# A change to a kernel

A Trainium2 kernel in raw Bass. Each change is traced through the code before it is run; then its result is given, and at the end why.

## The inputs

From the reference program:

~~~python
D_MODEL = 1024
BATCH = 1
SEQ = 1024
DEPTH = 2
DEC_BATCH = 8
DEC_SEQ = 4
PAST_LEN = 1024
PAGE_SIZE = 128
N_MIXERS = 2
N_META = 16
EPS = 1e-6
NEG_INF = -1e30
N_HEADS = 16
HEAD_DIM = D_MODEL // N_HEADS
N_KV_HEADS = 4
GROUP = N_HEADS // N_KV_HEADS
ATT_WIDTH = N_HEADS * HEAD_DIM
KV_WIDTH = N_KV_HEADS * HEAD_DIM
WINDOW = 128
ATT_BLOCK = 128
N_BUCKETS = 32
MAX_DISTANCE = 128
M_PROJ_FACTOR = 2
M_INNER = M_PROJ_FACTOR * D_MODEL
M_HEADS = 4
M_HEAD_DIM = M_INNER // M_HEADS
CONV_WIDTH = 4
MLSTM_CHUNK = 64
kernel_name = 'hybrid_swa_mlstm_meta_decode_step'
~~~

The reference program's inputs, by name, type and shape:

~~~text
x_prompt: float32 [1, 1024, 1024]
x_sample: float32 [8, 4, 1024]
cache_swa_k: float32 [1, 8, 128, 4, 64]
cache_swa_v: float32 [1, 8, 128, 4, 64]
cache_swa_meta_k: float32 [1, 8, 16, 4, 64]
cache_swa_meta_v: float32 [1, 8, 16, 4, 64]
state_mlstm_c: float32 [1, 8, 4, 512, 512]
state_mlstm_n: float32 [1, 8, 4, 512]
state_mlstm_m: float32 [1, 8, 4]
state_mlstm_conv: float32 [1, 8, 3, 2048]
meta_tokens: float32 [16, 1024]
rel_bias: float32 [32, 16]
norm_w: float32 [2, 1024]
swa_w_in: float32 [1, 1024, 2560]
swa_q_norm: float32 [1, 64]
swa_k_norm: float32 [1, 64]
swa_sinks: float32 [1, 16]
swa_w_out: float32 [1, 1024, 1024]
mlstm_w_in: float32 [1, 1024, 6144]
mlstm_conv_w: float32 [1, 4, 2048]
mlstm_conv_b: float32 [1, 2048]
mlstm_wq: float32 [1, 4, 512, 512]
mlstm_wk: float32 [1, 4, 512, 512]
mlstm_wv: float32 [1, 4, 512, 512]
mlstm_w_gates: float32 [1, 6144, 8]
mlstm_b_gates: float32 [1, 8]
mlstm_head_norm: float32 [1, 2048]
mlstm_skip: float32 [1, 2048]
mlstm_w_out: float32 [1, 2048, 1024]
~~~

## The kernel

This version passes the check below. Parts that the changes do not touch are left out, as marked.

~~~python
import numpy as np
import concourse.bass as bass
from concourse import mybir
F32 = mybir.dt.float32
F32R = mybir.dt.float32r
ALU = mybir.AluOpType
ACT = mybir.ActivationFunctionType
AX = mybir.AxisListType
D = 1024
SEQ = 1024
DECB = 8
DECT = 4
META = 16
NH = 16
HD = 64
KVH = 4
# ... lines 17 to 23 left out
NEG = -1e30
P = 128
NPR = META + SEQ
NSM = DECB * DECT
T = NPR + NSM
GRP = 358
TP = 3 * GRP
KT = D // P
NBLK = SEQ // WIN
# ... lines 33 to 37 left out
ICOL = 1 + NPR + DECB * (DECT + 1)
SR = 3 * NSM
GSTR = T // 4
class Idx:
    def __init__(self, a, g=0, U=0):
        self.a, self.g, self.U = a, g, U
    @property
    def v(self):
        return self.a + self.g * self.U if self.U else self.a
    def __add__(self, k):
        return Idx(self.a + k, self.g, self.U)
    def div(self, k):
        assert self.U % k == 0
        return self.a // k + self.g * (self.U // k) if self.U else self.a // k
    def mod(self, k):
        assert self.U % k == 0
        return self.a % k
# ... lines 55 to 57 left out
def due(n):
    n = n.v if isinstance(n, Idx) else n
    return max(n, 0) if isinstance(n, int) else n
def wait_apart(eng, sem, n):
    n = n.v if isinstance(n, Idx) else n
    if not isinstance(n, int):
# ... lines 64 to 82 left out
def build(nc, a, o):
    sems = {}
    sem_suffix = ['']
    def sem(name):
        if name not in sems:
            sems[name] = nc.alloc_semaphore(name + sem_suffix[0])
        return sems[name]
    BASE = 1152
    def sb(name, shape, off, dt=F32):
        assert BASE + off + 4 * int(np.prod(shape[1:])) <= 229368, name
        return nc.alloc_sbuf_tensor_at("sb_" + name, shape, dt, offset=BASE + off)
# ... lines 94 to 98 left out
    def const(name, shape):
        n = 4 * int(np.prod(shape[1:]))
        t = sb(name, shape, cur[0])
# ... lines 102 to 115 left out
    relb = const("relb", [NBK + 1, NH])
    onehot_at = cur[0]
    onehot = const("onehot", [NBK + 1, RROW])
    rtab = const("rtab", [NH, RROW])
    sinkc = const("sinkc", [NH, 1])
    sinkv = const("sinkv", [P, 1])
    headsel = const("headsel", [NH, P])
    wg = const("wg", [P, 12, 2 * MH])
    brow = const("brow", [P, 1])
    WB = 8704
    assert cur[0] <= WB
    NSLOT = 3
    SLOT = KT * P * 4
    wraw = [sb(f"wraw{i}", [P, KT * P], WB + i * SLOT) for i in range(NSLOT)]
    whi = [sb(f"whi{i}", [P, KT * P], WB + (NSLOT + i) * SLOT, F32R) for i in range(NSLOT)]
    wlo = [sb(f"wlo{i}", [P, KT * P], WB + (2 * NSLOT + i) * SLOT, F32R) for i in range(NSLOT)]
    BIG = WB + 3 * NSLOT * SLOT
    TB = -(-4 * TP // 32) * 32
    def tiles(name, n, first, dt=F32):
        return sb(name, [P, n, TB // 4], BIG + first * TB, dt)[:, :, 0:TP]
    hh, hl = tiles("hh", KT, 0, F32R), tiles("hl", KT, KT, F32R)
# ... lines 137 to 139 left out
    M0 = BIG + 28 * TB
    xtok = [sb(f"xtok{i}", [P, D], M0 + i * 4 * D) for i in range(3)]
# ... lines 142 to 144 left out
    RB = 223872
    rbn = sb("rbn", [P, TP], RB)
    at = [BIG]
    def abuf(name, shape):
        t = sb(name, shape, at[0])
# ... lines 150 to 155 stand in the diff
    probm = [abuf(f"probm{i}", [P, 64]) for i in range(2)]
# ... lines 157 to 163 stand in the diff
    def sbuf2(name, shape):
        t = sb(name, shape, S0[0])
        S0[0] += -(-4 * int(np.prod(shape[1:])) // 32) * 32
        return t
    ktok = sbuf2("ktok", [P, 3, 256])
    sinkb = sbuf2("sinkb", [P, NH])
    nsink = sbuf2("nsink", [P, NH])
# ... lines 171 to 177 left out
    qsb = [sbuf2(f"qsb{i}", [64, KVH, 32]) for i in range(2)]
    ktb = [sbuf2(f"ktb{i}", [64, KVH, SKEYS]) for i in range(2)]
    biasS = sbuf2("biasS", [P, SKEYS])
    probS = [sb(f"probS{i}", [P, SKEYS], BIG + 15 * TB + 608 * i) for i in range(2)]
    pts = [sb(f"pts{i}", [P, 3, P], BIG + 15 * TB + 1216 + 1536 * i) for i in range(2)]
    sstat = sbuf2("sstat", [P, 2, 6])
    obS = [sbuf2(f"obS{i}", [P, 64]) for i in range(2)]
    ogS = sbuf2("ogS", [P, KT, NSM])
    probM = sb("probM", [META, NH, META], BIG + 17408)
    assert S0[0] <= RB
    probMT = sb("probMT", [META, NH, META], BIG + 17408 + 4352)
    oh = tiles("oh", KT, 28, F32R)
    ol = tiles("ol", KT, 18, F32R)
    xres = [tiles(f"xres{i}", 1, 16 + i) for i in range(2)]
    acc, acc1 = tiles("acc", 1, 26), tiles("acc1", 1, 27)
    PARTS = [slice(0, 2 * GRP), slice(2 * GRP, TP)]
    h1h, h1l = tiles("h1h", KT, 0, F32R), tiles("h1l", KT, 8, F32R)
    xmh, xml = tiles("xmh", 4, 16, F32R), tiles("xml", 4, 20, F32R)
    xch, xcl = tiles("xch", 4, 24, F32R), tiles("xcl", 4, 28, F32R)
# ... lines 197 to 199 left out
    X0 = BIG + 39 * TB
    XPR = CW - 1 + NPR
    xr = [sb(f"xr{i}", [P, XPR + DECB * (CW - 1 + DECT) + 1], X0 + 4416 * i) for i in range(2)]
    assert X0 + 2 * 4416 <= RB
    cstate = sb("cstate", [P, 16, DECB * (CW - 1)], onehot_at)
    ctail = sb("ctail", [P, 16, 27], onehot_at + 1536)
    crow = sb("crow", [DECB * (CW - 1), INNER], BIG + 31 * TB)
    x1T = tiles("x1T", KT, 0)
    uh, ul = tiles("uh", 4, 8, F32R), tiles("ul", 4, 12, F32R)
    R0 = [BIG + 16 * TB]
    def rbuf(name, shape, dt=F32):
        t = sb(name, shape, R0[0], dt)
# ... lines 212 to 232 left out
    orow = sb("orow", [27, INNER], R0[0])
# ... lines 234 to 239 left out
    abc = rbuf("abc", [P, NPR])
    rss = rbuf("rss", [P, SR])
    ROWS = R0[0]
    rown = [sb(f"row{i}", [(MH, MH, MH, MH, MH, 2 * MH, P)[i], ICOL], ROWS + 4352 * i if i < 6 else RSUM) for i in range(7)]
# ... lines 244 to 263 left out
    assert R0[0] <= BIG + 32 * TB and ROWS + 6 * 4352 <= BIG + 32 * TB
    R0[0] = BIG + 32 * TB
    ytok = [sb(f"ytok{i}", [P, D], R0[0] + 4096 * i) for i in range(2)]
    cst = rbuf("cst", [P, 4, MD])
    ybuf = [sb(f"ybuf{i}", [P, NBLK, P], kv0 + 4096 * i) for i in range(2)]
# ... lines 269 to 276 left out
    qz = sb("qz", [P, DECB * (4 * NSM + DECT)], onehot_at)
# ... lines 278 to 291 left out
    rel_d = scratch("rel", [NH * HREL])
# ... lines 293 to 297 left out
    def split_hi(act, n, used):
        q = n.mod(NSLOT)
        act.wait_ge(sem(f"w_loaded{q}"), due(16 * n.div(NSLOT) + 16))
        act.wait_ge(sem("ps_full"), due(used))
        act.activation(whi[q][:, :], wraw[q][:, :], ACT.Copy).then_inc(sem("w_hi"), 1)
    def split_lo(dve, n):
        q = n.mod(NSLOT)
# ... lines 305 to 311 stand in the diff
        H = whi[q][:, :].rearrange("p (k m) -> p k m", k=k)
        L = wlo[q][:, :].rearrange("p (k m) -> p k m", k=k)
        for kk in range(k):
            if made is not None:
                pe.wait_ge(sem("rms_lo"), made + kk + 1)
            for i, (w, x) in enumerate(((H, ah), (H, al), (L, ah))):
                for g in groups:
# ... lines 319 to 324 stand in the diff
            last.then_inc(sem("ps_full"), 1)
    def v3(t):
        return t.rearrange("p (g c) -> p g c", g=3)
    LOG_EXP = "natural_log_exp_and_others"
    def norm_high(act, src, high, l, k):
        act.activation(high, src, ACT.Copy, scale=normw[:, l, k:k + 1]).then_inc(sem("rms_hi"), 1)
# ... lines 331 to 341 left out
    def norm_root(act, l):
        act.preload_act_table_set(LOG_EXP)
        for g in range(3):
            act.wait_ge(sem("norm_mm"), 3 * l + g + 1)
            act.activation(rbn[:, g * GRP:(g + 1) * GRP], pm[g % 2][:, 0:GRP], ACT.Ln, bias=epsc[:, 0:1], scale=1.0 / D)\
# ... lines 347 to 358 left out
    def hn_pe(pe, m, g):
# ... lines 360 to 362 left out
        pe.wait_ge(sem("hn_ln"), due(seq - 1))
# ... lines 364 to 366 left out
    def hn_act(act, m):
        r = rb[m.mod(2)]
        act.preload_act_table_set(LOG_EXP)
        act.wait_ge(sem("hn_done"), due(m + (-1)))
        for g in range(3):
            act.wait_ge(sem("hn_grp"), due(3 * m.v + g + 1))
            act.activation(r[:, 0, g * GRP:(g + 1) * GRP], pm[(3 * m.mod(2) + g) % 2][:, 0:GRP], ACT.Ln,
                           bias=epsc[:, 0:1], scale=1.0 / HD).then_inc(sem("hn_ln"), 1)
        act.wait_ge(sem("hn_ln"), due(3 * m.v + 3))
        act.activation(r[:, 0, :], r[:, 0, :], ACT.Exp, scale=-0.5).then_inc(sem("hn_rs"), 1)
    def hn_dve(dve, m):
        dve.wait_ge(sem("hn_rs"), due(m + 1))
        t = kqv[:, m.v, :]
        dve.scalar_tensor_tensor(t, t, qkw[:, (0 if m.v < 2 else 1):(1 if m.v < 2 else 2)], rb[m.mod(2)][:, 0, :],
                                 ALU.mult, ALU.mult).then_inc(sem("hn_done"), 1)
    S_BANK = [ps[0][:, 0, :], ps[0][:, 1, :], ps[1][:, 0, :], ps[1][:, 1, :]]
    T_BANK = [ps[0][:, 2, :], ps[1][:, 2, :]]
    UNITS = NBLK * KVH
    def keys_of(kv, f):
        return kqv[:, 0:2, 0:NPR] if kv % 2 == f else ksw[:, :, :]
    def att_scores(pe, s):
        kv, blk = s.mod(4), s.div(4)
        first = isinstance(blk, int) and blk == 0
# ... lines 390 to 402 left out
    def att_softmax_dve(dve, s):
        kv, q = s.mod(4), s.mod(4)
# ... lines 405 to 407 left out
        for j in range(2):
            last = dve.scalar_tensor_tensor(prob[q][:, 2 * j:2 * j + 2, :], ps[j][:, 0:2, 0:KEYS], HD ** -0.5,
                                            bias[:, 4 * kv + 2 * j:4 * kv + 2 * j + 2, :], ALU.mult, ALU.add)
            last.then_inc(sem("biased"), 1)
        dve.wait_ge(sem("biased"), due(2 * s.v + 2))
        dve.sem_inc(sem("s_read"), 1)
# ... lines 414 to 420 left out
    def att_exp(act, s):
        q = s.mod(4)
        act.wait_ge(sem("a_done"), due(s + 1))
        for g in range(4):
            act.activation(prob[q][:, g, :], prob[q][:, g, :], ACT.Exp, bias=stat[:, q, 1, g:g + 1],
# ... lines 426 to 462 left out
    def att_values(pe, s):
        kv, q, blk = s.mod(4), s.mod(2), s.div(4)
        def chunk(c):
            for f in range(2):
                last = pe.matmul(pm[q][64 * f:64 * f + 64, 0:256], vtok[:, blk + c, 64 * kv:64 * kv + 64],
# ... lines 468 to 479 left out
        kv, q, blk = s.mod(4), s.mod(2), s.div(4)
# ... lines 481 to 486 left out
        kv, q, blk = s.mod(4), s.mod(2), s.div(4)
# ... lines 488 to 491 left out
        kv, q, blk = s.mod(4), s.mod(2), s.div(4)
# ... lines 493 to 509 left out
    HF = [(H % 2, slice(64 * (H % 2), 64 * (H % 2) + 64)) for H in range(NH)]
    def v16(t):
        return t.rearrange("p (h k) -> p h k", h=NH)
    mstat = stat[0:META, :, :, :].rearrange("p a b c -> p (a b c)")
    def meta_pe(pe):
        pe.wait_ge(sem("o_lo"), UNITS)
        for H in range(NH):
# ... lines 517 to 520 left out
    def meta_turn(pe):
        pe.wait_ge(sem("m_norm"), 1)
        for H in range(NH):
            last = pe.transpose(ps[0][0:META, 2, 16 * H:16 * H + 16], probM[:, H, :], ident[0:META, 0:META])
        last.then_inc(sem("m_turned"), 1)
    def meta_values(pe):
        pe.wait_ge(sem("m_tcopied"), 1)
        for H in range(NH):
            kv, r = H // 4, HF[H][1]
            last = pe.matmul(ps[1][r, 2, 16 * (H // 2):16 * (H // 2) + 16], vtok[0:META, 0, 64 * kv:64 * kv + 64],
                             probMT[:, H, :], start=True, stop=True, skip_group_check=True)
        last.then_inc(sem("m_out"), 1)
    def meta_dve(dve):
        dve.wait_ge(sem("m_scores"), 1)
        for f in range(2):
            mm = dve.scalar_tensor_tensor(
                probM[:, :, :].rearrange("p (j f) k -> p j f k", f=2)[:, :, f, :],
                pm[f][0:META, 0:P].rearrange("p (j k) -> p j k", k=META), HD ** -0.5,
                bias[0:META, :, P:P + META].rearrange("p (j f) k -> p j f k", f=2)[:, :, f, :],
# ... lines 540 to 542 left out
        dve.tensor_reduce(mstat[:, 0:16], probM[:, :, :], AX.X, ALU.max).then_inc(sem("m_v"), 1)
# ... lines 544 to 547 left out
        dve.tensor_tensor(probM[:, :, :], probM[:, :, :],
                          mstat[:, 0:16].rearrange("p (h a) -> p h a", a=1).to_broadcast([META, NH, META]),
                          ALU.subtract).then_inc(sem("m_v"), 1)
        dve.wait_ge(sem("m_exp"), 1)
        dve.tensor_reduce(mstat[:, 32:48], probM[:, :, :], AX.X, ALU.add).then_inc(sem("m_v"), 1)
# ... lines 553 to 557 left out
        dve.tensor_tensor(probM[:, :, :], probM[:, :, :],
                          mstat[:, 32:48].rearrange("p (h a) -> p h a", a=1).to_broadcast([META, NH, META]),
                          ALU.mult).then_inc(sem("m_norm"), 1)
        dve.wait_ge(sem("m_turned"), 1)
        dve.tensor_copy(probMT[:, :, :], v16(ps[0][0:META, 2, 0:256])).then_inc(sem("m_tcopied"), 1)
# ... lines 563 to 570 left out
    def meta_act(act):
        act.wait_ge(sem("m_v"), 5)
        act.activation(mstat[:, 16:32], mstat[:, 16:32], ACT.Exp)
        act.activation(probM[:, :, :], probM[:, :, :], ACT.Exp).then_inc(sem("m_exp"), 1)
# ... lines 575 to 585 left out
    def samp_queries_dve(dve, b):
        q = b.mod(2)
        dve.wait_ge(sem("sa_scores"), due(b + (-1)))
        c = bass.ds(NPR + b.v * DECT, DECT)
        for f in range(2):
            r = slice(64 * f, 64 * f + 64)
            for kv in range(KVH):
# ... lines 593 to 597 left out
    def samp_turn_keys(pe, b):
# ... lines 599 to 602 left out
        for kv in range(KVH):
            pe.transpose(ps[0][0:64, 2, kv * P:(kv + 1) * P], kc[q][:, 64 * kv:64 * kv + 64], ident[:, :])
        for kv in range(KVH):
# ... lines 606 to 608 left out
    def samp_keys_act(act, b):
# ... lines 610 to 612 left out
        act.activation(ktb[q][:, :, META:META + WIN], ps[0][0:64, 2, :].rearrange("d (h k) -> d h k", h=KVH), ACT.Copy)
        act.activation(ktb[q][:, :, 0:META], pm[q][0:64, 404:468].rearrange("d (h k) -> d h k", h=KVH), ACT.Copy)\
            .then_inc(sem("sa_keys"), 1)
    def samp_scores(pe, b):
# ... lines 617 to 620 left out
        for kv in range(KVH):
# ... lines 622 to 635 left out
    def samp_exp(act, b):
# ... lines 637 to 639 left out
        act.activation(probS[q][:, :], probS[q][:, :], ACT.Exp, bias=st[:, 1:2], accum_out=st[:, 2:3])
        act.activation(st[:, 3:4], sinks[:, 0:1], ACT.Exp, bias=st[:, 1:2]).then_inc(sem("sa_exp"), 1)
# ... lines 642 to 656 left out
    def samp_values(pe, b):
# ... lines 658 to 660 left out
        for kv in range(KVH):
# ... lines 662 to 681 left out
    def samp_gate(dve, b):
        q = b.mod(2)
        dve.wait_ge(sem("sa_ot"), due(b + 1))
        for f in range(2):
            r = slice(64 * f, 64 * f + 64)
            for kv in range(KVH):
                src = pm[q][0:HD, P + 32 * kv:P + 32 * kv + 16].rearrange("d (a f t) -> d a f t", f=2, t=DECT)[:, :, f, :]
                last = dve.tensor_tensor(ogS[r, 2 * kv:2 * kv + 2, bass.ds(b.v * DECT, DECT)], src,
                                         gate[r, 2 * kv:2 * kv + 2, bass.ds(NPR + b.v * DECT, DECT)], ALU.mult)
        last.then_inc(sem("sa_gated"), 1)
    NS0, NS1 = 20, 16
# ... lines 693 to 727 left out
    def x1_evict(dve, j, part, split=True):
        n, c = NS0 + KT * part + j, PARTS[part]
        x = xres[j % 2][:, 0, c]
        src = ps[j % 2][:, 2 * part:2 * part + 2 - part, 0:GRP]
        dve.wait_ge(sem("ps_full"), n + 1)
# ... lines 733 to 736 left out
        dve.sem_inc(sem(f"ps_free{j % 2}"), 1)
        norm_low(dve, x, h1h[:, j, c], h1l[:, j, c], 1, j, KT + KT * part + j)
        if split:
            split_lo(dve, Idx(n + 3))
    def x1_high(act, j, part):
        n, c = NS0 + KT * part + j, PARTS[part]
# ... lines 743 to 745 left out
    def x1_square(gp, j, part):
# ... lines 747 to 749 left out
        if j == 0:
            gp.tensor_tensor(acc[:, 0, c], x, x, ALU.mult).then_inc(sem("x1_sq"), 1)
            gp.sem_inc(sem("x1_add"), 1)
# ... lines 753 to 757 left out
    def x1_load(sp, j, part):
        m, c = KT * part + j, PARTS[part]
        n = NS0 + 3 + m
        if n < NS0 + NS1:
            t = (n - NS0) % KT
            slot_load(sp, Idx(n), w_out0[:, :, t * P:(t + 1) * P], KT)
        else:
            slot_load(sp, Idx(n), *p1_source(0, n - NS0 - NS1))
# ... lines 766 to 774 left out
    def x1_spill(sp, m):
        j, c = m % KT, PARTS[m // KT]
        sp.wait_ge(sem("x1_done"), m + 1)
        sp.dma_start(x1T_d[j][:, c], xres[j % 2][:, 0, c]).then_inc(sem(f"x1_out{j % 2}"), 16)
    TURNS = [(10, 0, META)] + [(10, META + P * i, P) for i in range(NBLK)] + [(10, NPR, NSM)] \
        + [(0, 0, META), (0, META + P * (NBLK - 1), P), (0, NPR, NSM)]
# ... lines 781 to 788 stand in the diff
                last = pe.transpose(turn_place(n)[0:r, j * P:(j + 1) * P], kqv[:, t + j, c:c + r], ident[:, :])
            last.then_inc(sem("tk_turned"), 1)
# ... lines 791 to 803 stand in the diff
    def turned_all(eng):
        eng.wait_ge(sem("tk_copied0"), (len(TURNS) + 1) // 2)
        eng.wait_ge(sem("tk_copied1"), len(TURNS) // 2)
    L1S, L1T = NS0 + NS1, NS0 + NS1
    HS, HT = 18, 24
    w_in1 = a["mlstm_w_in"][0].rearrange("(k p) n -> p k n", p=P)
# ... lines 810 to 818 left out
    def p1_source(h, j):
        F = dense(h)
# ... lines 821 to 831 left out
    def tile_of(h, j):
        F = dense(h)
        return j if j < F else F + 2 * (j - F)
    def p1_sp(sp, h):
        for j in range(HS):
            if isinstance(h, int) and h == 0 and j < 3:
# ... lines 838 to 840 left out
            if j == 6:
                sp.wait_ge(sem("gate_mm"), 12 * h)
                sp.wait_ge(sem("gate_zero"), 1)
                for i, part in enumerate((2, 0, 1)):
# ... lines 845 to 855 left out
    def p1_gp(gp, h):
        for t in range(4):
# ... lines 858 to 865 left out
            gp.tensor_copy(dst[:, 0:CW - 1], x[:, NPR:XPR])
# ... lines 867 to 869 left out
            gp.tensor_tensor(xml[:, t, 0:NPR], x[:, CW - 1:XPR], xmh[:, t, 0:NPR].bitcast(F32), ALU.subtract)
            gp.tensor_tensor(xml[:, t, NPR:T].rearrange("p (b t) -> p b t", b=DECB), smp(x)[:, :, CW - 1:],
                             xmh[:, t, NPR:T].bitcast(F32).rearrange("p (b t) -> p b t", b=DECB), ALU.subtract)\
# ... lines 873 to 875 left out
    def p1_pe(pe, h):
        F = dense(h)
        for j in range(F + 6):
            n = slot1(h, j)
            if j < F:
                if isinstance(h, int) and h == 0 and j == 0:
                    product(pe, n, tile1(h, j), KT, 0, h1h, h1l, made=2 * KT, mid=lambda kk: norm_mid(pe, 1, acc, kk))
                    gate_init(pe)
                else:
                    product(pe, n, tile1(h, j), KT, 0, h1h, h1l)
                continue
            ah, al = (xmh, xml) if j < F + 2 else (xch, xcl)
# ... lines 888 to 892 left out
            for c in range(2):
                i = 2 * (j - F) + c
                product(pe, n, tile1(h, F + i), 4, c, ah, al)
# ... lines 896 to 899 left out
    def norm_mid(pe, l, total, kk):
        if kk == 5:
            norm_sum(pe, total, l, 0)
            norm_sum(pe, total, l, 1)
        if kk == 7:
# ... lines 905 to 918 left out
    def p1_act(act, h):
# ... lines 920 to 924 left out
        F, last = dense(h), last_head(h)
        for j in range(F + 6):
            t, kind = step_of(h, j)
            K4 = 4 * h + t + 1
            if j < F:
                split_hi(act, slot1(h, j + 3), tile1(h, tile_of(h, j)) + 1)
                if kind == 0:
# ... lines 932 to 937 left out
                    act.activation(xmh[:, t, 0:NPR], x[:, CW - 1:XPR], ACT.Copy)
                    act.activation(xmh[:, t, NPR:T].rearrange("p (b t) -> p b t", b=DECB), smp(x)[:, :, CW - 1:], ACT.Copy)\
# ... lines 940 to 951 left out
            for c in range(2):
# ... lines 953 to 957 left out
                act.wait_ge(sem("ps_full"), due(m + 1))
# ... lines 959 to 970 left out
                act.sem_inc(sem(f"ps_free{c}"), 1)
# ... lines 972 to 979 left out
    def p1_dve(dve, h):
# ... lines 981 to 984 left out
        for j in range(F + 6):
# ... lines 986 to 989 left out
            if j < F:
                x, y = xr[t % 2], xc[t % 2]
                dve.wait_ge(sem("ps_full"), due(tile1(h, j) + 1))
                if kind == 0:
                    dve.wait_ge(sem("xm_lo"), due(4 * h + t - 1))
                    scaled(dve, x[:, CW - 1:CW - 1 + 2 * GRP].rearrange("p (g c) -> p g c", g=2), s, 0, 2)
                    dve.tensor_tensor(x[:, CW - 1 + 2 * GRP:XPR], ps[s][:, 2, 0:NPR - 2 * GRP], rbn[:, 2 * GRP:NPR], ALU.mult)
                    dve.tensor_tensor(smp(x)[:, :, CW - 1:],
                                      ps[s][:, 2, NPR - 2 * GRP:T - 2 * GRP].rearrange("p (b t) -> p b t", b=DECB),
                                      rbn[:, NPR:T].rearrange("p (b t) -> p b t", b=DECB), ALU.mult).then_inc(sem("xm_in"), 1)
                    dve.wait_ge(sem("xm_in"), K4)
                    dve.sem_inc(sem(f"ps_free{s}"), 1)
                elif kind == 1:
# ... lines 1003 to 1007 left out
                    dve.sem_inc(sem(f"ps_free{s}"), 1)
                else:
# ... lines 1010 to 1014 left out
                    dve.sem_inc(sem(f"ps_free{s}"), 1)
            if not (final and j == F + 5):
                split_lo(dve, slot1(h, j + 3))
            if j >= F:
                continue
            if kind == 0:
                dve.wait_ge(sem("ctx"), K4)
                xs, ys = smp(x), y[:, 0, NPR:T].rearrange("p (b t) -> p b t", b=DECB)
                for w in range(CW):
                    cw = convw_h[:, w, t:t + 1]
                    if w == 0:
                        dve.tensor_scalar(y[:, 0, 0:NPR], x[:, w:w + NPR], cw, convb_h[:, t:t + 1], ALU.mult, ALU.add)
                        last = dve.tensor_scalar(ys, xs[:, :, w:w + DECT], cw, convb_h[:, t:t + 1], ALU.mult, ALU.add)
                    else:
                        dve.wait_ge(sem("conv_step"), due(4 * c + w if isinstance(c, int) else 16 * h + 4 * t + w))
                        dve.scalar_tensor_tensor(y[:, 0, 0:NPR], x[:, w:w + NPR], cw, y[:, 0, 0:NPR], ALU.mult, ALU.add)
# ... lines 1031 to 1033 left out
                dve.sem_inc(sem("conv_done"), 1)
                dve.sem_inc(sem("ctx_free"), 1)
# ... lines 1036 to 1049 left out
    S1 = 1 + NPR
# ... lines 1051 to 1055 left out
    def blocks(x):
        return x[:, 1 + META:1 + NPR].rearrange("r (b t) -> r b t", b=NBLK)
# ... lines 1058 to 1063 left out
    def og_pe(pe, i, mid):
# ... lines 1065 to 1070 left out
        for kk in range(KT):
            for t, (w, x) in enumerate(((H, h1h), (H, h1l), (L, h1h))):
                for g in range(3):
                    last = pe.matmul(ps[i % 2][:, g, 0:GRP], w[:, kk, :], x[:, kk, g * GRP:(g + 1) * GRP],
                                     start=(kk == 0 and t == 0), stop=(kk == KT - 1 and t == 2))
            if kk in mid:
                mid[kk]()
# ... lines 1078 to 1102 left out
    def gates_sp(sp):
# ... lines 1104 to 1128 left out
        sp.dma_start(o["prompt_mlstm_m"][0, 0].rearrange("(h a) -> h a", a=1), mm_[:, NPR:NPR + 1]).then_inc(sem("m_out"), 16)
# ... lines 1130 to 1141 left out
        sp.dma_start(abc[:, :], dram(arow_d, 1, [[0, P], [1, NPR]])).then_inc(sem("abc_in"), 16)
# ... lines 1143 to 1150 left out
    def gates_gp(gp):
        steps = [(fi[:, :], 0.0), (msk[:, :], 1.0), (msk[:, 0:2], 0.0), (blocks(msk)[:, :, 0], 0.0),
                 (sfirst(msk), 0.0), (sfirst(msk, 1), 0.0), (rs[:, :], 0.0), (col[:, :, :], 0.0), (qz[:, :], 0.0)]
        for n, (t, v) in enumerate(steps):
            gp.wait_ge(sem("row_zero"), due(n))
            if t.tensor is qz:
# ... lines 1157 to 1159 left out
    def gates_dve(dve):
# ... lines 1161 to 1168 left out
        n = NPR - 3 * GSTR
# ... lines 1170 to 1175 left out
        dve.sem_inc(sem("i_rows"), 1)
# ... lines 1177 to 1182 left out
        done(dve.memset(lf[:, 0:1], NEG))
        done(dve.memset(sfirst(lf), NEG))
# ... lines 1185 to 1189 left out
        last = slice(META, META + P * NBLK + 1, P)
# ... lines 1191 to 1205 left out
        dve.sem_inc(sem("exp_args"), 1)
# ... lines 1207 to 1216 left out
        dve.sem_inc(sem("col_ev"), 1)
# ... lines 1218 to 1224 left out
        dve.sem_inc(sem("col_done"), 1)
        og_evict(dve, 2)
    def gates_act(act):
# ... lines 1228 to 1240 left out
        act.activation(cb[:, :], cb[:, :], ACT.Ln, bias=ones[0:MH, 0:1]).then_inc(sem("f_ln"), 1)
# ... lines 1242 to 1297 left out
    COL0 = [0] + [META + P * i for i in range(NBLK)] + [NPR]
# ... lines 1299 to 1338 left out
    def samp_load(sp, h):
        wait_apart(sp, sem("ul_done"), NCH * h)
        for i, src in enumerate((q_d, ga_d, gb_d)):
            sp.dma_start(smin[:, i, :, :], src[bass.ds(4 * h, 4), :, NPR:T].rearrange("k p t -> p k t")).then_inc(sem("smin"), 16)
        for i, src in enumerate((k_d, v_d)):
            for r in range(3):
                sp.dma_start(kv3[:, i, :, NSM * r:NSM * r + NSM], src[bass.ds(4 * h, 4), :, NPR:T].rearrange("k p t -> p k t"))\
                    .then_inc(sem("smin"), 16)
    def chunk_load(sp, h, c):
        n = ROWN[c]
        first = isinstance(h, int) and h == 0
# ... lines 1350 to 1353 left out
        for i, src in enumerate((q_d, k_d, v_d)):
# ... lines 1355 to 1359 left out
    def chunk_gates(sp, h, c):
        n = ROWN[c]
        first = isinstance(h, int) and h == 0
        if not first or c > 1:
            wait_apart(sp, sem("u_add"), NCH * h + c - 1 if c > 1 else NCH * h)
        for i, src in enumerate((ga_d, gb_d)):
# ... lines 1366 to 1372 left out
    def cell_sp(sp, h):
# ... lines 1374 to 1383 left out
        first = isinstance(h, int) and h == 0
        if not first:
            samp_load(sp, h)
        for c in range(2):
# ... lines 1388 to 1390 left out
            if c == 0 and not first:
                sp.wait_ge(sem("w_done"), NCH * h)
                sp.dma_start(abc[:, :], dram(arow_d, ICOL * h + 1, [[0, P], [1, NPR]])).then_inc(sem("abc_in"), 16)
# ... lines 1394 to 1424 left out
    def cell_gp(gp, h, entry=False):
# ... lines 1426 to 1511 left out
        if isinstance(h, int) and h == 0:
            enter()
            gp.wait_ge(sem("og_full"), 4)
            for n, t in enumerate((uh, ul)):
# ... lines 1516 to 1538 left out
    def cell_pe(pe, h, entry=False):
# ... lines 1540 to 1612 left out
        for c in range(NP):
# ... lines 1614 to 1631 left out
            for i, (w, v) in enumerate(((swh, vh), (swh, vl), (swl, vh))):
# ... lines 1633 to 1640 left out
            for k in range(4):
# ... lines 1642 to 1645 left out
                for i, (w, v) in enumerate(((kh, vh), (kh, vl), (kl, vh))):
# ... lines 1647 to 1661 left out
        def out_part(i, groups, rows=range(4)):
# ... lines 1663 to 1665 left out
            for k in rows:
                for t, (w, x) in enumerate(((H, uh), (H, ul), (L, uh))):
                    for g in groups:
# ... lines 1669 to 1709 left out
    def cell_act(act, h, entry=False):
        def weights(c):
# ... lines 1712 to 1716 left out
            else:
# ... lines 1718 to 1720 left out
                act.activation(wnt[r][:, 0:n], abc[:, COL0[c]:COL0[c] + n], ACT.Exp, bias=hbc[:, 0, c:c + 1])\
# ... lines 1722 to 1724 left out
            act.activation(W[0:m, 0:n], E[0:m, 0:n], ACT.Exp, bias=hcol[0:m, c, 0:1]).then_inc(sem("w_done"), 1)
# ... lines 1726 to 1744 left out
        def norm(c):
# ... lines 1746 to 1749 left out
            act.activation(v, v, ACT.Ln, bias=epsc[0:n, 0:1]).then_inc(sem("h_ln"), 1)
# ... lines 1751 to 1756 left out
            act.activation(hb[r][0:n, :], pm[0][0:n, :], ACT.Identity, scale=x[:, 12:13], bias=x[:, 13:14])\
# ... lines 1758 to 1774 left out
        if isinstance(h, int) and h == 0:
# ... lines 1776 to 1795 left out
    def cell_dve(dve, h, entry=False):
# ... lines 1797 to 1906 left out
        def enter_sums():
# ... lines 1908 to 1916 left out
            dve.sem_inc(sem("small_read"), 1)
        if entry:
            return enter_set, enter_samples, enter_first, enter_sums
        if isinstance(h, int) and h == 0:
# ... lines 1921 to 1930 left out
        for c in range(NP):
# ... lines 1932 to 1955 left out
            dve.sem_inc(sem("small_read"), 1)
# ... lines 1957 to 1978 left out
        if isinstance(h, int) and h == 0:
# ... lines 1980 to 1993 left out
    def final_pe(pe):
# ... lines 1995 to 1999 left out
        for j in range(KT):
            last = pe.transpose(ps[1][0:NSM, j // 4, (j % 4) * P:(j % 4) * P + P], x1T[:, j, NPR:T], ident[:, :])
# ... lines 2002 to 2036 left out
    with nc.Block() as block:
        @block.sync
        def _(sp):
# ... lines 2040 to 2046 left out
            for n in range(3):
                slot_load(sp, Idx(n), w_in0[:, :, in_order[n]:in_order[n] + P], KT)
            sp.wait_ge(sem("xt_ev"), NTT)
            for k in range(KT):
                sp.dma_start(xT_d[k], xT[:, k, :]).then_inc(sem(f"xT_saved{k}"), 16)
            for n in range(3, NS0):
# ... lines 2053 to 2059 stand in the diff
            sp.wait_ge(sem("rel_saved"), 16)
            def bias_load(kv, cols, off, row):
                sp.dma_start(bias[:, 4 * kv:4 * kv + 4, cols],
# ... lines 2063 to 2071 stand in the diff
            for g in range(4):
                sp.dma_start(vbd[META * g:META * g + META, :, 64 * g:64 * g + 64],
                             vtok[0:META, 0, :].rearrange("k (h d) -> k h d", h=KVH)).then_inc(sem("vbd_in"), 16)
            for kv in range(KVH):
                sp.wait_ge(sem("biased"), 2 * kv + 2)
                bias_load(kv, slice(2 * P, KEYS), RBAND + RMETA, 0)
                bias_load(kv, slice(0, P), P - 1, RROW)
            sp.wait_ge(sem("g_attn"), 8)
            for H in range(NH):
# ... lines 2081 to 2090 left out
            sp.dma_start(vnew_d.rearrange("b t c -> (b t) c"), vtok[0:NSM, NBLK + 1, :]).then_inc(sem("vnew"), 16)
# ... lines 2092 to 2094 left out
            for name, tok, last, src in (("k", ktok, 1, knew_d), ("v", vtok, NBLK, vnew_d)):
# ... lines 2096 to 2119 left out
        def _(gp):
# ... lines 2121 to 2123 left out
            gp.wait_ge(sem("g_const"), 3)
            gp.memset(relb[NBK:NBK + 1, :], NEG).then_inc(sem("g_const"), 1)
            gp.wait_ge(sem("xt_ev"), NTT)
            for k in range(4, KT):
                gp.tensor_tensor(xsq[k][:, 0, :], xT[:, k, :], xT[:, k, :], ALU.mult).then_inc(sem("sq_pool"), 1)
# ... lines 2129 to 2138 stand in the diff
            for t in (qsb[0], qsb[1]):
                gp.memset(t[:, :, :], 0.0).then_inc(sem("g_attn"), 1)
            gp.wait_ge(sem("g_attn"), 5)
            gp.memset(biasS[:, :], 0.0).then_inc(sem("g_attn"), 1)
            gp.wait_ge(sem("gate_in"), KT)
            gp.memset(oh[:, :, T:TP].bitcast(F32), 0.0).then_inc(sem("g_attn"), 1)
            gp.memset(ol[:, :, T:TP].bitcast(F32), 0.0).then_inc(sem("g_attn"), 1)
            def att_step(s):
                if not (isinstance(s.v, int) and s.v + 1 >= UNITS):
                    att_scale(gp, s + 1)
                if not (isinstance(s.v, int) and s.v == 0):
# ... lines 2150 to 2158 left out
            gp.sem_inc(sem("sq_sum"), 1)
            gp.wait_ge(sem("ps_full"), L1T)
# ... lines 2161 to 2173 left out
        def _(pe):
# ... lines 2175 to 2179 left out
            pe.matmul(pm[0][0:NH, 160:160 + RROW - RBAND], relb[:, :], onehot[:, RBAND:RROW], start=True, stop=True)
            pe.matmul(pm[1][0:NH, 0:RBAND], relb[:, :], onehot[:, 0:RBAND], start=True, stop=True)\
# ... lines 2182 to 2192 left out
                last = pe.transpose(pm[1][:, 24 * k:24 * k + 24], crow[:, k * P:(k + 1) * P], ident[0:24, 0:24])
            last.then_inc(sem("ctx_t"), 1)
            def in_step(n):
                hn = None
                if n.v == 1:
                    hn = lambda kk: norm_mid(pe, 0, xsq[0], kk)
# ... lines 2199 to 2215 stand in the diff
            def att_step(s):
                att_turn(pe, s)
                if s.v + 3 < UNITS:
                    att_scores(pe, s + 3)
                att_values(pe, s)
# ... lines 2221 to 2223 left out
            def out_tile(j, groups, mid=None, ends=True):
                product(pe, Idx(NS0 + j), Idx(NS0 + j), KT, 0, oh, ol, mid, None, groups, ends)
            def second_mid(kk):
                if kk == 3:
                    meta_values(pe)
            def first_mid(kk):
                if kk == 4:
                    samp_scores(pe, Idx(0))
            pe.wait_ge(sem("sa_bias"), 16 * 2 * NH)
# ... lines 2233 to 2238 left out
            out_tile(1, (0,), lambda kk: samp_pe(pe, 0, {0: 0, 3: 2, 6: 4}.get(kk)))
            for j in range(2, KT):
                out_tile(j, (0, 1), lambda kk: samp_pe(pe, *samp_at(8 * (j - 2) + kk)))
# ... lines 2242 to 2246 left out
        def _(act):
# ... lines 2248 to 2257 left out
            act.dma_start(sinkc[:, :], dram(a["swa_sinks"], 0, [[1, NH], [1, 1]])).then_inc(sem("consts"), 16)
# ... lines 2259 to 2264 left out
            for k in range(KT):
                norm_high(act, xT[:, k, :], hh[:, k, :], 0, k)
# ... lines 2267 to 2274 left out
            act.dma_start(dram(rel_d, 0, [[HREL, NH], [RROW + 1, P], [1, RROW]]),
                          rtab[:, :].rearrange("h (a u) -> h a u", a=1).to_broadcast([NH, P, RROW])).then_inc(sem("rel_saved"), 16)
            def in_step(n, kind):
# ... lines 2278 to 2280 left out
                if kind == 2:
                    act.wait_ge(sem(f"ps_free{n.mod(2)}"), due(n.div(2) + 1))
                    g = gate[:, n.v - 12, :]
                    act.activation(g, g, ACT.Silu).then_inc(sem("gate_in"), 1)
                if isinstance(n.v, int) and 9 <= n.v < 19:
# ... lines 2286 to 2288 left out
            sweep(act, 10, 2, 6, lambda n: in_step(n, 1), peel=0)
            sweep(act, 12, 8, 6, lambda n: in_step(n, 2), peel=0)
            def att_step(s):
                att_turned_act(act, s)
                if not (isinstance(s.v, int) and s.v + 2 >= UNITS):
# ... lines 2294 to 2301 stand in the diff
            meta_act(act)
            samp_keys_act(act, Idx(0))
            samp_exp(act, Idx(0))
            samp_act(act, 0, 1)
            x1_high(act, 0, 0)
            samp_act(act, 0, 4)
            x1_high(act, 1, 0)
            for x in range(SLOTS):
                samp_act(act, *samp_at(x))
                if tile_end(x) is not None:
                    x1_high(act, tile_end(x), 0)
                if x == 47:
                    act.wait_ge(sem("sa_gated"), DECB)
                    act.activation(oh[:, :, NPR:T], ogS[:, :, :], ACT.Copy).then_inc(sem("sa_hi"), 1)
# ... lines 2316 to 2325 left out
        def _(dve):
# ... lines 2327 to 2330 left out
            dve.tensor_copy(rtab[:, RBAND:RROW], pm[0][0:NH, 160:160 + RROW - RBAND]).then_inc(sem("vcols"), 1)
            dve.tensor_copy(rtab[:, 0:RBAND], pm[1][0:NH, 0:RBAND]).then_inc(sem("vcols"), 1)
# ... lines 2333 to 2339 left out
            for k in range(KT):
                if k in (0, 2, 4):
                    split_lo(dve, Idx(k // 2))
                norm_low(dve, xT[:, k, :], hh[:, k, :], hl[:, k, :], 0, k, k)
            dve.wait_ge(sem("ctx_t"), 1)
            dve.tensor_copy(cstate[:, :, :].rearrange("p k c -> p (k c)"), pm[1][:, 0:384]).then_inc(sem("ctx_kept"), 1)
            for n, (i, j) in enumerate(((0, 1), (2, 3), (0, 2), (0, 4))):
# ... lines 2347 to 2352 left out
            dve.sem_inc(sem("sq_sum"), 1)
            dve.wait_ge(sem("norm_rec"), 1)
            def in_step(n):
                if isinstance(n.v, int) and n.v >= 10:
                    hn_dve(dve, n + (-10))
                dve.wait_ge(sem("ps_full"), n.v + 1)
                if n.v < KT:
# ... lines 2360 to 2381 stand in the diff
                if not (isinstance(s.v, int) and s.v + 3 >= UNITS):
                    if isinstance(s.v, int) and s.v + 3 < 8:
                        dve.wait_ge(sem(f"bias_in{(s.v + 3) % 4}"), 32 * ((s.v + 3) // 4) + 32)
                    att_softmax_dve(dve, s + 3)
                att_gate(dve, s)
            sweep(dve, 0, UNITS, 8, att_step, peel=1, tail=1)
            meta_dve(dve)
            dve.wait_ge(sem("sa_bias"), 16 * 2 * NH)
# ... lines 2390 to 2396 left out
            split_lo(dve, Idx(NS0 + 3))
            x1_evict(dve, 1, 0, split=False)
            behind = 1
            for x in range(SLOTS):
                samp_dve(dve, *samp_at(x))
                if samp_at(x)[1] == 5 and behind is not None:
                    split_lo(dve, Idx(NS0 + behind + 3))
                    behind = None
                if tile_end(x) is not None:
                    x1_evict(dve, tile_end(x), 0, split=False)
                    behind = tile_end(x)
                if x == 47:
                    dve.wait_ge(sem("sa_hi"), 1)
                    dve.tensor_tensor(ol[:, :, NPR:T], ogS[:, :, :], oh[:, :, NPR:T].bitcast(F32), ALU.subtract)\
                        .then_inc(sem("sa_lo"), 1)
            split_lo(dve, Idx(NS0 + behind + 3))
# ... lines 2413 to 2445 left out
def constants():
    headsum = np.kron(np.eye(2, dtype=np.float32), np.ones((64, 64), np.float32))
    headsel = np.zeros((NH, P), np.float32)
    for H in range(NH):
        headsel[H, 32 * (H // 4) + DECT * (H % 4):][:DECT] = 1.0
    j, t = np.arange(P)[:, None], np.arange(P)[None]
    tri = np.where(j > t, np.float32(NEG), np.float32(0))
    j, t = j[:NSM], t[:, :NSM]
    trism = np.where((j > t) | (j // DECT != t // DECT), np.float32(NEG), np.float32(0))
    trism = np.concatenate([trism, trism, np.full_like(trism, NEG)])
# ... lines 2456 to 2461 left out
OUTPUTS = (
    ("y_prompt", (1, SEQ, D)),
    ("y_sample", (DECB, DECT, D)),
    ("prompt_swa_k", (1, 1, WIN, KVH, HD)),
    ("prompt_swa_v", (1, 1, WIN, KVH, HD)),
    ("prompt_swa_meta_k", (1, 1, META, KVH, HD)),
    ("prompt_swa_meta_v", (1, 1, META, KVH, HD)),
# ... lines 2469 to 2472 left out
    ("sample_swa_k", (1, DECB, WIN, KVH, HD)),
    ("sample_swa_v", (1, DECB, WIN, KVH, HD)),
# ... lines 2475 to 2490 left out
~~~

## The check

Each version is built for the chip and then run in the instruction-level simulator with its race detector on. The run must end, and the outputs must be finite and agree with the reference within bounds. A version can fail by a data race, a semaphore race, a deadlock, NaN or inf, wrong values, a read of memory that it has not written, or a refusal by the build. The simulator fills memory that was never written with NaN and refuses most reads of bytes that still belong to an earlier tile. The race detector takes semaphore waits and drains, with what follows from them, as order. Queue order serves between TensorE's matmuls and transposes, except in the row-tile case below; on another engine it does not order a compute instruction's write after an earlier compute instruction's read, whatever the distance. It also counts as data races, when nothing orders them, two engines on one PSUM bank and 32-partition quadrant, reads included; two matmuls from different row tiles of one tiling mode into one bank and quadrant; and two Pool instructions in which different Q7 cores both read or both write the same 16 partitions, the cores being counted from each operand's start partition. A wait on an engine's compute instruction covers its earlier compute instructions. Most reads of SBUF or PSUM bytes last written under another tensor's name are refused, padding included.

## Change 1, to the kernel above

~~~diff
--- before.py
+++ after.py
@@ -150,6 +150,7 @@
         at[0] += -(-4 * int(np.prod(shape[1:])) // 32) * 32
         assert at[0] <= BIG + 16 * TB
         return t
+    ksw = abuf("ksw", [P, 2, NPR])
     bias = abuf("bias", [P, NH, KEYS])
     V0 = BIG + 26 * TB
     prob = [abuf(f"prob{i}", [P, 4, KEYS]) for i in range(3)] + [sb("prob3", [P, 4, KEYS], V0)]
@@ -157,7 +158,6 @@
     probT = [abuf(f"probT{i}", [P, 8 * P]) for i in range(2)]
     probTm = [abuf(f"probTm{i}", [64, P]) for i in range(2)]
     og = [sb(f"og{i}", [P, 2, P], V0 + 4352 + 2048 + 1024 * i) for i in range(2)]
-    ksw = abuf("ksw", [P, 2, NPR])
     vtok = abuf("vtok", [P, NBLK + 2, 256])
     vbd = abuf("vbd", [64, KVH, 256])
     S0 = [BIG + 36 * TB]
@@ -305,7 +305,7 @@
         dve.wait_ge(sem("w_hi"), due(n + 1))
         dve.tensor_tensor(wlo[q][:, :], wraw[q][:, :], whi[q][:, :].bitcast(F32), ALU.subtract)\
             .then_inc(sem("w_lo"), 1)
-    def product(pe, n, mt, k, c, ah, al, mid=None, made=None, groups=(0, 1, 2), ends=True):
+    def product(pe, n, mt, k, c, ah, al, mid=None, made=None, groups=(0, 1, 2), ends=True, freed=None):
         q, s = n.mod(NSLOT), mt.mod(2)
         pe.wait_ge(sem("w_lo"), due(n + 1))
         pe.wait_ge(sem(f"ps_free{s}"), due(mt.div(2)))
@@ -319,6 +319,8 @@
                     last = pe.matmul(ps[s][:, g, 0:GRP], w[:, kk, c * P:(c + 1) * P],
                                      x[:, kk, g * GRP:(g + 1) * GRP],
                                      start=(kk == 0 and i == 0), stop=(kk == k - 1 and i == 2))
+            if freed is not None and kk < k - 1:
+                last.then_inc(sem(freed), 1)
             if mid is not None:
                 mid(kk)
         if ends:
@@ -781,8 +783,9 @@
     TURN_BANK = [pm[0], pm[1], ps[0][:, 2, :], ps[1][:, 2, :]]
     def turn_place(n):
         return TURN_BANK[n % 4][:, 0:256]
-    def turn_pe(pe):
-        for n, (t, c, r) in enumerate(TURNS):
+    def turn_pe(pe, begin, end):
+        for n in range(begin, end):
+            t, c, r = TURNS[n]
             if n >= 4:
                 pe.wait_ge(sem(f"tk_copied{n % 2}"), (n - 4) // 2 + 1)
             for j in range(2):
@@ -791,13 +794,13 @@
     def turned_token(n):
         t, c, r = TURNS[n]
         return (vtok[0:r, n, :] if t == 10 else ktok[0:r, n - 10, :]), turn_place(n)[0:r, :]
-    def turn_dve(dve):
-        for n in range(0, len(TURNS), 2):
+    def turn_dve(dve, turns):
+        for n in turns:
             dve.wait_ge(sem("tk_turned"), n + 1)
             dst, at_ = turned_token(n)
             dve.tensor_copy(dst, at_).then_inc(sem("tk_copied0"), 1)
-    def turn_act(act):
-        for n in range(1, len(TURNS), 2):
+    def turn_act(act, turns):
+        for n in turns:
             act.wait_ge(sem("tk_turned"), n + 1)
             dst, at_ = turned_token(n)
             act.activation(dst, at_, ACT.Copy).then_inc(sem("tk_copied1"), 1)
@@ -2053,7 +2056,7 @@
                 slot_load(sp, Idx(n), w_in0[:, :, in_order[n]:in_order[n] + P], KT)
             for n in range(NS0, NS0 + 3):
                 slot_load(sp, Idx(n), w_out0[:, :, (n - NS0) * P:(n - NS0 + 1) * P], KT)
-            sp.wait_ge(sem("ps_full"), NS0)
+            sp.wait_ge(sem("hh_freed"), 2)
             sp.wait_ge(sem("hn_done"), 2)
             sp.dma_start(ksw[0:64, :, :], kqv[64:128, 0:2, 0:NPR]).then_inc(sem("ks_in"), 16)
             sp.dma_start(ksw[64:128, :, :], kqv[0:64, 0:2, 0:NPR]).then_inc(sem("ks_in"), 16)
@@ -2063,9 +2066,11 @@
                              dram(rel_d, 4 * kv * HREL + off, [[row, P], [HREL, 4], [1, cols.stop - cols.start]]))\
                     .then_inc(sem(f"bias_in{kv}"), 16)
             for kv in range(KVH):
+                sp.wait_ge(sem("hh_freed"), 3 + kv)
                 bias_load(kv, slice(2 * P, KEYS), RBAND + P - 1, RROW)
                 bias_load(kv, slice(P, 2 * P), 2 * P - 1, RROW)
                 if kv == 0:
+                    sp.wait_ge(sem("hn_done"), 9)
                     sp.dma_start(sinkb[:, :], dram(a["swa_sinks"], 0, [[0, P], [1, NH]])).then_inc(sem("sinkb_in"), 16)
             sp.wait_ge(sem("tk_copied0"), 1)
             sp.wait_ge(sem("g_attn"), 3)
@@ -2129,10 +2134,14 @@
             for n, (i, j) in enumerate(((4, 5), (6, 7), (4, 6))):
                 gp.wait_ge(sem("sq_pool"), 4 + n)
                 gp.tensor_tensor(xsq[i][:, 0, :], xsq[i][:, 0, :], xsq[j][:, 0, :], ALU.add).then_inc(sem("sq_pool"), 1)
+            for kv in range(KVH):
+                gp.wait_ge(sem("hh_freed"), 3 + kv)
+                gp.memset(bias[:, 4 * kv:4 * kv + 4, 0:P], NEG).then_inc(sem("bias_set"), 1)
             gp.wait_ge(sem("ps_full"), NS0)
-            gp.memset(bias[:, :, 0:P], NEG).then_inc(sem("g_attn"), 1)
             gp.memset(vtok[:, 0, :], 0.0).then_inc(sem("g_attn"), 1)
             gp.memset(vbd[:, :, :], 0.0).then_inc(sem("g_attn"), 1)
+            gp.wait_ge(sem("bias_set"), 4)
+            gp.sem_inc(sem("g_attn"), 1)
             gp.wait_ge(sem("g_const"), 4)
             gp.wait_ge(sem("g_attn"), 3)
             gp.wait_ge(sem("hn_done"), 10)
@@ -2199,17 +2208,20 @@
                 if isinstance(n.v, int) and n.v >= 10:
                     m = n + (-10)
                     hn = lambda kk: hn_pe(pe, m, kk - 3) if 3 <= kk < 6 else None
-                product(pe, n, n, KT, 0, hh, hl, hn, 0 if isinstance(n.v, int) and n.v == 0 else None)
+                product(pe, n, n, KT, 0, hh, hl, hn, 0 if isinstance(n.v, int) and n.v == 0 else None,
+                        freed="hh_freed" if n.v == NS0 - 1 else None)
             sweep(pe, 0, 10, 6, in_step, peel=0)
             sweep(pe, 10, 10, 6, in_step, peel=0)
             pe.wait_ge(sem("ps_free0"), NS0 // 2)
+            pe.wait_ge(sem("hn_ln"), 30)
+            turn_pe(pe, 0, 3)
             pe.wait_ge(sem("ps_free1"), NS0 // 2)
-            pe.wait_ge(sem("hn_ln"), 30)
-            turn_pe(pe)
             pe.wait_ge(sem("hn_done"), 10)
             pe.wait_ge(sem("ks_in"), 32)
             att_scores(pe, Idx(0))
+            turn_pe(pe, 3, 6)
             att_scores(pe, Idx(1))
+            turn_pe(pe, 6, len(TURNS))
             turned_all(pe)
             att_scores(pe, Idx(2))
             pe.wait_ge(sem("vbd_in"), 64)
@@ -2294,8 +2306,9 @@
                     att_exp(act, s + 2)
                 if not (isinstance(s.v, int) and s.v == 0):
                     att_high(act, s + (-1))
-            turn_act(act)
+            turn_act(act, (1, 3))
             att_exp(act, Idx(0))
+            turn_act(act, (5, 7, 9, 11))
             att_exp(act, Idx(1))
             sweep(act, 0, UNITS, 8, att_step, peel=1, tail=1)
             att_high(act, Idx(UNITS - 1))
@@ -2360,22 +2373,29 @@
                     dve.wait_ge(sem(f"xT_saved{n.v}"), 16)
                 dst = kqv[:, n.v, :] if n.v < 12 else gate[:, n.v - 12, :]
                 scaled(dve, v3(dst), n.mod(2), 0, 3).then_inc(sem(f"ps_free{n.mod(2)}"), 1)
-                split_lo(dve, n + 3)
+                if n.v < NS0 - 1:
+                    split_lo(dve, n + 3)
             sweep(dve, 0, 10, 6, in_step, peel=0)
             sweep(dve, 10, 10, 6, in_step, peel=0)
-            dve.wait_ge(sem("g_attn"), 3)
-            turn_dve(dve)
-            dve.wait_ge(sem("gate_in"), KT)
             dve.wait_ge(sem("sinkb_in"), 16)
             dve.tensor_scalar(nsink[:, :], sinkb[:, :], -1.0, None, ALU.mult).then_inc(sem("nsink"), 1)
             dve.tensor_copy(sinks[:, 0:1], sinkv[:, 0:1]).then_inc(sem("nsink"), 1)
             dve.tensor_scalar(sinks[:, 1:2], sinkv[:, 0:1], -1.0, None, ALU.mult).then_inc(sem("nsink"), 1)
             dve.wait_ge(sem("nsink"), 3)
+            dve.wait_ge(sem("g_attn"), 1)
+            turn_dve(dve, (0, 2))
             for s in range(3):
                 dve.wait_ge(sem(f"bias_in{s}"), 32)
+                dve.wait_ge(sem("bias_set"), s + 1)
                 att_softmax_dve(dve, Idx(s))
+                if s == 0:
+                    turn_dve(dve, (4,))
                 if s == 1:
+                    turn_dve(dve, (6, 8, 10))
                     att_den(dve, Idx(0))
+            dve.wait_ge(sem("gate_in"), KT)
+            dve.wait_ge(sem("bias_set"), 4)
+            split_lo(dve, Idx(NS0 + 2))
             def att_step(s):
                 if not (isinstance(s.v, int) and s.v + 1 >= UNITS):
                     att_den(dve, s + 1)
~~~

### Trace

1. The hunks in order:
- `ksw` becomes the first `abuf`, so `bias`, `prob0..2`, `probm`, `probT` and `probTm` move up; `vtok` and `vbd` follow.
- `product` gains `freed`, a semaphore increment per kk on PE.
- `turn_pe(begin, end)`, `turn_dve(turns)` and `turn_act(turns)` take ranges or lists in place of the whole of `TURNS`.
- SP: the `ksw` copies wait for `hh_freed` 2, the bias loads for 3+kv, and the `sinkb` load for `hn_done` 9.
- Pool: the bias memset is cut in four on `bias_set`; `g_attn` is re-counted with a `sem_inc`.
- PE: product 19 passes `hh_freed`; the turns are split 0..2, 3..5, 6..end around the first scores.
- ACT: turns (1,3), then (5,7,9,11) around `att_exp(0)`.
- DVE: the last `split_lo` is delayed; nsink moves first; turns are spread as (0,2), (4,), (6,8,10); there are new waits on `bias_set`.

2. Layout. TP = 1074 and TB = 4320, so `abuf` may use 16·4320 = 69120 bytes. `ksw` is 2·1040·4 = 8320 bytes at 0..8320. With KEYS = 272, `bias` is 17408 bytes at 8320..25728. Three `prob` reach 38784, `probm` 39296, `probT` 47488, `probTm` 48512, `vtok` 58752, `vbd` 62848. The sum is the same as before, so space is no issue, and `vtok` and `vbd` stay where they were.

3. Are the early writes over `hh` safe? Tile kk of `hh` ends at 4320(kk+1). In product 19 the increment sits on the last matmul of each kk, after the H·ah, H·al and L·ah terms, for kk 0..6, so `hh_freed` ends at 7. `ksw` ends at 8320, below 8640 (two tiles). Bias quarters end at 12672, 17024, 21376 and 25728, against 12960, 17280, 21600 and 25920 for counts 3, 4, 5, 6. The waits `3 + kv` close it. Every n from 10 up must be a Python integer, because `isinstance(n.v, int) and n.v >= 10` selects hn, so `n.v == NS0 - 1` is met exactly once.

4. `probM` is fixed at `BIG + 17408`, formerly on `prob0`, and is now inside `bias`: bias offset 9088..10112. `probMT`, at 21760, is bias offset 13440..14464. Does this destroy a bias still needed? `meta_dve` reads columns P..P+16 of each head: head 8's lie at 9216..9280, which is exactly probM head 2, written by the same f=0 instruction. Head 9's lie at 10304, outside. Head 12's, at 13568, lie in `probMT`, which is written only after `m_turned`, well after that read. So one instruction overwrites one of its own inputs, with head 2 streaming out before head 8 is read. Whether the value survives depends on how an instruction's reads and writes interleave; this is a real hazard on a streaming engine, but it comes late, after the attention sweep.

5. `g_attn`. Pool now does `gp.memset(vtok[:, 0, :], 0.0).then_inc(sem("g_attn"), 1)`, the vbd memset likewise, `gp.wait_ge(sem("bias_set"), 4)`, `gp.sem_inc(sem("g_attn"), 1)`. The bias memsets precede the vtok memset, so that wait says nothing about vtok or vbd. The Trainium skill (PSUM page) states that a sequencer-only increment can fire while earlier engine work is in flight. DVE's `dve.wait_ge(sem("g_attn"), 1)` could then be met by the `sem_inc` with the vtok memset unfinished, after which turn 0 writes `vtok[0:16, 0, :]`. Elsewhere in the kernel several `sem_inc` are preceded by a wait on the engine's own work, as with `biased` before `s_read`. This is a possible semaphore race, dependent on how `sem_inc` is issued. The waits for 3 need all three increments and are sound.

6. `sinkb` sits at 36·TB + 3072, after `ktok`. What lived there is in left-out lines; the `hn_done` 9 wait plausibly frees a buffer last used by m = 8. It cannot hang, since `hn_dve` for m = 8 runs in DVE step 18 and waits on none of the new SP loads.

7. Turn progress by hand. `TURNS` has 1 + 8 + 1 + 3 = 13 entries, n = 0..12. PE issues 0, 1, 2 after `ps_free0` 10 and `hn_ln` 30; they go to pm0, pm1 and ps[0] bank 2, so ps[1] is not needed yet. Then come scores(0) and turns 3, 4, 5. Turn 4 needs `tk_copied0` ≥ 1 and turn 5 needs `tk_copied1` ≥ 1: DVE copies 0 and 2 before softmax(0), ACT copies 1 and 3 before `att_exp(0)`. Both are satisfied.

8. Next, scores(1), then turns 6..12. Turn 6 needs `tk_copied0` 2 (turn 2), 7 needs `tk_copied1` 2 (turn 3), 8 needs `tk_copied0` 3 (turn 4, copied after softmax(0)), 9 needs `tk_copied1` 3 (turn 5), 10 needs `tk_copied0` 4 (turn 6), 11 needs `tk_copied1` 4 (turn 7), 12 needs `tk_copied0` 5 (turn 8). DVE copies 6, 8, 10 after softmax(1), whose scores were issued before turn 6. All thirteen transposes can therefore be issued.

9. Then `turned_all(pe)`: `eng.wait_ge(sem("tk_copied0"), (len(TURNS) + 1) // 2)` asks for 7, and `tk_copied1` for 6. ACT copies 1, 3, 5, 7, 9, 11: six, enough. DVE copies (0, 2), (4,), (6, 8, 10): six. The old `range(0, len(TURNS), 2)` gave 0, 2, 4, 6, 8, 10, 12: seven. Is turn 12 copied elsewhere? The old single call `turn_dve(dve)` is removed, the three new calls appear in full in one contiguous hunk, and only `turn_dve` increments `tk_copied0` in the printed lines. Turn 12, the sample keys into `ktok[0:32, 2, :]`, is never copied.

10. Consequence: `tk_copied0` stops at 6 and PE stands before `att_scores(pe, Idx(2))`. DVE does `att_den(0)`, then softmax(2), which needs the scores of s = 2 that PE never issues. ACT can finish `att_exp(1)` but then depends on PE's attention steps. SP and Pool cannot raise `tk_copied0`. The wait is unsatisfiable on every schedule.

11. Ranking: the missing seventh copy is certain and stops the kernel before the attention sweep. The `g_attn` ambiguity precedes it in time but depends on the treatment of `sem_inc`; the probM overlap lies after the hang and is never reached. The forecast is a deadlock at `turned_all` on PE.

Verdict before the run: it deadlocks (chance of passing: 3 in 100).

### Result

The version failed with a semaphore race.

~~~text
SemaphoreRace: DVE (I-12181) waits for semaphore $128 g_attn >= 1, which can be met by Pool (I-794) (incremented it to 1) and also by Pool (I-794) (incremented it to 1), Pool (I-795) (incremented it to 2), Pool (I-797) (incremented it to 3), Pool (I-801) (incremented it to 4), Pool (I-802) (incremented it to 5), Pool (I-804) (incremented it to 6): on hardware the wait may pass after either.
~~~

## Trying a fix

Step 5: DVE's wait for `g_attn` 1 counts the vtok memset (likely Pool I-794), but I-797 (`sem_inc`) is not ordered after it. Pool must wait between them; `bias_set` has the same slip. Steps 9 and 4 name two further faults, mended too.

~~~diff
--- before.py
+++ after.py
@@ -184,7 +184,7 @@
     obS = [sbuf2(f"obS{i}", [P, 64]) for i in range(2)]
     ogS = sbuf2("ogS", [P, KT, NSM])
-    probM = sb("probM", [META, NH, META], BIG + 17408)
+    probM = sb("probM", [META, NH, META], BIG + 8320 + 17408)
     assert S0[0] <= RB
-    probMT = sb("probMT", [META, NH, META], BIG + 17408 + 4352)
+    probMT = sb("probMT", [META, NH, META], BIG + 8320 + 17408 + 4352)
     oh = tiles("oh", KT, 28, F32R)
     ol = tiles("ol", KT, 18, F32R)
@@ -2137,7 +2137,9 @@
             for kv in range(KVH):
                 gp.wait_ge(sem("hh_freed"), 3 + kv)
+                gp.wait_ge(sem("bias_set"), kv)
                 gp.memset(bias[:, 4 * kv:4 * kv + 4, 0:P], NEG).then_inc(sem("bias_set"), 1)
             gp.wait_ge(sem("ps_full"), NS0)
             gp.memset(vtok[:, 0, :], 0.0).then_inc(sem("g_attn"), 1)
+            gp.wait_ge(sem("g_attn"), 1)
             gp.memset(vbd[:, :, :], 0.0).then_inc(sem("g_attn"), 1)
             gp.wait_ge(sem("bias_set"), 4)
@@ -2392,5 +2394,5 @@
                     turn_dve(dve, (4,))
                 if s == 1:
-                    turn_dve(dve, (6, 8, 10))
+                    turn_dve(dve, (6, 8, 10, 12))
                     att_den(dve, Idx(0))
             dve.wait_ge(sem("gate_in"), KT)
~~~

Each uncounted Pool increment now follows the counted ones through a wait. Turn 12 brings `tk_copied0` to 7; its transpose needs only turn 8's copy, so no cycle arises. The 8320-byte shift puts `probM` and `probMT` back on `prob0` and `prob1`. The remaining risk is in left-out lines: the earlier writes of `sinkb`, `nsink` and `ktok` may overlap a buffer still in use, and other waits may have uncounted increments. Chance of passing: 66 in 100.

The patched version passed the check.

It was not run on a chip. The patch cures the race, but no run tested a hunk alone. "`bias_set` has the same slip" is not shown: only memsets feed it, with no bare `sem_inc`, and in the check a wait on an engine's compute instruction covers its earlier compute instructions. Those waits, and the `vbd` memset held behind `vtok`'s, likely add spare order; a wait just before the `sem_inc` would likely do.

## Why change 1 failed

The rule comes from the message: a wait that different increments can meet is a race. A bare `sem_inc` is the increment to watch, because it follows only what Pool has waited for, and `gp.wait_ge(sem("bias_set"), 4)` covers memsets issued before the `vtok` one. Before the change DVE waited for `g_attn` 3, which counted all three increments, and later ones stood behind Pool's own wait for 3.

The second fault has its own rule: the copies handed out in parts must add up to the count in `turned_all`.

On a chip, the GPSIMD page says a Q7 core starts its next instruction while others still work, and the PSUM page that a sequencer instruction does not wait for completion. The count could reach 1 with `vtok` rows still to be zeroed, and a late zero could overwrite meta values. Not run there.

The trace in hindsight. The forecast was a deadlock; the first failure was the race that step 5 had described. Step 5 quoted the right lines and the rule, then left it as "possible", "dependent on how `sem_inc` is issued". Step 11 ranked it below the hang for that reason, though the check counts such a wait as a failure in itself, and DVE reaches it before PE can stand at `turned_all`.

Steps 9 and 10 hold as a second fault: six even copies against `(len(TURNS) + 1) // 2` = 7. The patched version adds the seventh with `(6, 8, 10, 12)`. The hang itself was not run.

Step 4's overlap is also gone there: 8320 more bytes move `probM` to 25728, where `bias` ends. Its clash of head 2 with head 8 follows from the offsets it gives; whether values would go wrong was not run.

To carry over. When a wait for the first unit of a semaphore is added while several increments on one engine feed it, check that each increment it does not count, a bare `sem_inc` above all, is ordered after the wait itself or after the completion of the work whose increment it counts. If one is ordered after neither, count the wait as a failure of this check, met before any later hang.
